# A change to a kernel

A Trainium2 kernel in Tile for eight cores. Each change is traced through the code before it is run; then its result is given, and at the end why.

## The inputs

From the reference program:

~~~python
D_MODEL = 1024
BATCH = 1
SEQ = 256
DEPTH = 1
HEAD_DIM = 128
H_DELTA = D_MODEL // HEAD_DIM
DK_DELTA = HEAD_DIM
DV_DELTA = HEAD_DIM
CONV_WIDTH = 4
CHUNK = 64
H_DIFF = D_MODEL // HEAD_DIM
DH_DIFF = HEAD_DIM // 2
DV_DIFF = HEAD_DIM
Q_BLOCK = 128
N_BUCKETS = 32
MAX_DISTANCE = 128
N_EXPERTS = 32
TOP_K = 4
D_FF = D_MODEL
SWIGLU_LIMIT = 7.0
SWIGLU_ALPHA = 1.702
EXPERT_BLOCK = 256
EPS = 1e-6
W_DELTA_QK = H_DELTA * DK_DELTA
W_DELTA_V = H_DELTA * DV_DELTA
W_DIFF_QK = H_DIFF * 2 * DH_DIFF
W_DIFF_V = H_DIFF * DV_DIFF
CONV_CH = 2 * W_DELTA_QK + W_DELTA_V
IN_SPLITS = (W_DELTA_QK, W_DELTA_QK, W_DELTA_V, W_DELTA_V, H_DELTA, H_DELTA,
             W_DIFF_QK, W_DIFF_QK, W_DIFF_V, D_MODEL, D_MODEL)
D_IN = sum(IN_SPLITS)
kernel_name = 'hybrid_gdn_diffattn_moe_block'
_drawn_inputs = setup_float32
def setup_float32(seed: int = 0) -> dict:
    key = jax.random.key(0)
    ks = jax.random.split(key, 24)
    def nrm(k, shape, scale):
        return scale * jax.random.normal(k, shape, jnp.float32)
    dt = jnp.exp(jax.random.uniform(ks[5], (DEPTH, H_DELTA), jnp.float32, math.log(1e-3), math.log(1e-1)))
    return {
        'x': nrm(ks[0], (BATCH, SEQ, D_MODEL), 1.0),
        'g_mix': 1.0 + nrm(ks[1], (DEPTH, D_MODEL), 0.02),
        'w_in': nrm(ks[2], (DEPTH, D_MODEL, D_IN), D_MODEL ** -0.5),
        'b_gate': nrm(ks[3], (DEPTH, 2, D_MODEL), 0.1),
        'conv_w': nrm(ks[4], (DEPTH, CONV_WIDTH, CONV_CH), CONV_WIDTH ** -0.5),
        'a_log': jnp.log(jax.random.uniform(ks[6], (DEPTH, H_DELTA), jnp.float32, 1.0, 16.0)),
        'dt_bias': dt + jnp.log(-jnp.expm1(-dt)),
        'g_delta_out': 1.0 + nrm(ks[7], (DEPTH, DV_DELTA), 0.02),
        'q_norm': 1.0 + nrm(ks[8], (DEPTH, DH_DIFF), 0.02),
        'k_norm': 1.0 + nrm(ks[9], (DEPTH, DH_DIFF), 0.02),
        'lambda_q1': nrm(ks[10], (DEPTH, DH_DIFF), 0.1),
        'lambda_k1': nrm(ks[11], (DEPTH, DH_DIFF), 0.1),
        'lambda_q2': nrm(ks[12], (DEPTH, DH_DIFF), 0.1),
        'lambda_k2': nrm(ks[13], (DEPTH, DH_DIFF), 0.1),
        'g_subln': 1.0 + nrm(ks[14], (DEPTH, DV_DIFF), 0.02),
        'rel_bias': nrm(ks[15], (N_BUCKETS, H_DIFF), 0.5),
        'w_o': nrm(ks[16], (DEPTH, D_MODEL, D_MODEL), D_MODEL ** -0.5),
        'g_ffn': 1.0 + nrm(ks[17], (DEPTH, D_MODEL), 0.02),
        'w_router': nrm(ks[18], (DEPTH, D_MODEL, N_EXPERTS), D_MODEL ** -0.5),
        'b_router': nrm(ks[19], (DEPTH, N_EXPERTS), 0.01),
        'w_up': nrm(ks[20], (DEPTH, N_EXPERTS, D_MODEL, 2 * D_FF), D_MODEL ** -0.5),
        'b_up': nrm(ks[21], (DEPTH, N_EXPERTS, 2 * D_FF), 0.02),
        'w_down': nrm(ks[22], (DEPTH, N_EXPERTS, D_FF, D_MODEL), D_FF ** -0.5),
        'b_down': nrm(ks[23], (DEPTH, N_EXPERTS, D_MODEL), 0.02),
    }
def setup_float32(seed=0):
    import zlib
    import numpy as np
    out = dict(_drawn_inputs(seed))
    spreads = {}
    factors = {'lambda_q1': 5.385, 'b_up': 5.65, 'b_down': 6.483, 'g_delta_out': 3.145}
    for name, (base, spread) in spreads.items():
        noise = np.random.default_rng([zlib.crc32(name.encode()), seed]).standard_normal(out[name].shape)
        drawn = base * np.exp(spread * noise) if base else spread * noise
        out[name] = __import__('jax').numpy.asarray(drawn.astype(out[name].dtype))
    for name, factor in factors.items():
        out[name] = (out[name] * factor).astype(out[name].dtype)
    return out
def setup_inputs():
    return {k: jnp.asarray(v).astype(jnp.bfloat16) for k, v in setup_float32(0).items()}
~~~

## The kernel

This version passes the check below. Parts that the changes do not touch are left out, as marked.

~~~python
from contextlib import ExitStack
import numpy as np
import ml_dtypes
import concourse.bass as bass
from concourse import mybir
BF = mybir.dt.bfloat16
HF = mybir.dt.float16
F32 = mybir.dt.float32
A = mybir.AluOpType
ACT = mybir.ActivationFunctionType
AX = mybir.AxisListType
ET = mybir.EngineType
EPS = 1e-6
ALL = [list(range(8))]
SEQ = ["m", "d", "m", "m", "b", "f", "d", "m", "b", "f", "d", "m", "f", "d", "m", "m", "r", "f", "f", "f",
 "mqfl", "mqfl", "mqvfl", "mvqfl", "mvqfgl", "mvqfg", "mvqfg", "mvqfg", "mvqfg", "mvqfgg", "mfgg", "mfgg", "mfgg", "mfgg", "fgg",
 "mf", "mf", "f", "m"]
CAP = 64
GATE = 23
NWARM = 12
def input_shard_spec():
    a = ("core_a", "core_b", "hbm")
    return {
        "w_up": (None, a, None, None),
        "w_down": (None, a, None, None),
        "b_up": (None, a, None),
        "b_down": (None, a, None),
        "w_o": (None, a, None),
        "a_log": (None, a),
        "dt_bias": (None, a),
        "rel_bias": (None, a),
    }
def _pack(cols):
    off, o = {}, 0
    for k, v in cols.items():
        off[k] = (o, o + v.shape[1])
        o += v.shape[1]
    return np.concatenate([np.asarray(v, np.float32) for v in cols.values()], 1).astype(np.float16), off
def _consts():
    i = np.arange(128)
    j, q = i[:, None], i[None, :]
    keep, mixc = {}, {}
    keep["ones"] = np.ones((128, 128))
    keep["su"] = (j < q).astype(np.float32)
    keep["sel16"] = (j % 16 == np.arange(16)[None, :]).astype(np.float32)
    for t in range(2):
        keep[f"selr{t}"] = (t * 16 + j % 16 == np.arange(32)[None, :]).astype(np.float32)
    keep["iota"] = np.broadcast_to(np.arange(1, CAP + 1)[None, :], (128, CAP))
    mixc["J"] = np.eye(128)[::-1]
    for n, s in enumerate([1, 2, 4, 8]):
        mixc[f"m{n}"] = -((j // (2 * s) == q // (2 * s)) & (j % (2 * s) < s) & (q % (2 * s) >= s)).astype(np.float32)
    mixc["tri"] = (j <= q).astype(np.float32)
    n = np.arange(256)
    nf = np.maximum(n, 1).astype(np.float32)
    large = 16 + (np.log(nf / np.float32(16)) / np.float32(np.log(8.0)) * np.float32(16)).astype(np.int32)
    bucket = np.where(n < 16, n, np.minimum(large, 31))
    oh = np.zeros((32, 384), np.float32)
    for m in range(256):
        oh[bucket[255 - m], m] = 1
    s4 = np.zeros((4, 4, CAP), np.float32)
    for k in range(4):
        s4[k, k, :] = 1
    bf = ml_dtypes.bfloat16
    return _pack(keep), _pack(mixc), oh.astype(bf), s4.reshape(4, 4 * CAP).astype(bf), np.eye(128).astype(np.float16)
def kernel(tc, ins, outs):
    nc = tc.nc
    V, S, T, G, SP = nc.vector, nc.scalar, nc.tensor, nc.gpsimd, nc.sync
    out = outs[0]
    (ck, koff), (cm, moff), coh, cs4, cid = _consts()
    h_k = nc.inline_tensor(ck, name="cst_k")
    h_m = nc.inline_tensor(cm, name="cst_m")
    h_oh = nc.inline_tensor(coh, name="cst_oh")
    h_s4 = nc.inline_tensor(cs4, name="cst_s4")
    h_id = nc.inline_tensor(cid, name="cst_id")
    def dep(a, b):
        tc.add_manual_dep(
            a.ins, b.ins.name,
            mybir.DependencyInfo(mybir.DependencyClass.Sync, mybir.DependencyReason.DATA), reason="order")
    with ExitStack() as st:
        cp = st.enter_context(tc.sbuf_pool(name="cp", bufs=1))
        wp = st.enter_context(tc.sbuf_pool(name="wp", bufs=28))
        cur = [cp]
        ps = st.enter_context(tc.psum_pool(name="ps", bufs=1))
        def sb(shape, dt, name, tag=None, bufs=None):
            return cur[0].tile(shape, dt, name=name, tag=tag or name, bufs=bufs)
        def x4(shape, dt, name):
            return cp.tile(shape, dt, name=name, tag="x4", bufs=2)
        def big(shape, dt, name):
            return wp.tile(shape, dt, name=name, tag="w")
        def bank(shape, dt, name, tag="b", bufs=8):
            return ps.tile(shape, dt, name=name, tag=tag, bufs=bufs)
        CK = sb([128, ck.shape[1]], HF, "CK")
        ident = sb([128, 128], HF, "ident")
        identb = sb([128, 128], BF, "identb")
        xo = sb([32, 1024], BF, "xo")
        bup = sb([128, 2048], BF, "bup")
        bdn = sb([4, 1024], BF, "bdn")
        s4 = sb([128, 4, CAP], BF, "s4")
        rowT = sb([128, 40], F32, "rowT")
        hgf = sb([128, 8, 128], F32, "hgf")
        hgb = hgf[:].rearrange("p a f -> p (a f)").bitcast(BF).rearrange("p (q t f) -> p q t f", q=4, t=2)
        hgw = sb([128, 2, 32], F32, "hgw")
        x2r = sb([128, 256], F32, "x2r")
        hrowf = sb([128, 128], F32, "hrowf")
        hrow = hrowf[:].bitcast(BF)
        wrow = sb([32, 32], F32, "wrow")
        wrg = sb([128, 8, 32], F32, "wrg")
        wr = sb([128, 8, 32], BF, "wr")
        epsT = sb([128, 1], F32, "epsT")
        gfk = sb([128, 8], BF, "gfk")
        ones = sb([128, 128], HF, "ones")
        br = sb([32, 32], BF, "br")
        mst = ExitStack()
        cur[0] = mst.enter_context(tc.sbuf_pool(name="mx", bufs=1))
        def ckc(n):
            a, b = koff[n]
            return CK[:, a:b]
        nm_ = cm.shape[1]
        CM = sb([128, nm_ + 5 * 128], HF, "CM")
        for n, o in (("tri1", 0), ("bd", 1), ("m4", 2), ("m5", 3), ("m6", 4)):
            moff[n] = (nm_ + o * 128, nm_ + o * 128 + 128)
        def cc(n):
            a, b = moff[n]
            return CM[:, a:b]
        def build_masks():
            G.memset(cc("tri1"), 1.0)
            G.memset(CM[:, nm_ + 128:], 0.0)
            for n, w, v in (("bd", 64, 1.0), ("m6", 64, -1.0), ("m5", 32, -1.0), ("m4", 16, -1.0)):
                for p in range(0, 128, 64 if n == "bd" else 2 * w):
                    c = moff[n][0] + p + (0 if n == "bd" else w)
                    G.memset(CM[p:p + w, c:c + w], v)
        triw = CM[:, moff["tri"][0]:moff["tri"][0] + 256]
        x_sb = x4([128, 2, 1024], BF, "x_sb")
        rows = sb([8, 128], BF, "rows")
        for t in range(2):
            SP.dma_start(out=x_sb[:, t, :], in_=ins["x"][0, t * 128:(t + 1) * 128, :])
        S.dma_start(out=ident[:], in_=h_id[:])
        S.dma_start(out=rows[0:8, :], in_=ins["g_mix"].rearrange("o (k c) -> (o k) c", k=8))
        pid = nc.partition_id()
        rowsB = sb([14, 128], BF, "rowsB")
        wib = [big([128, 2, 8, 128], BF, f"wi{i}") for i in range(5)]
        wi = [wib[i // 2][:, i % 2] for i in range(9)]
        offs = [1024, 0, 2048, 5136, 4112, 6160, 3072, 7184, 8208]
        w3 = ins["w_in"][0].rearrange("(k p) c -> p k c", p=128)
        wba = sb([128, 8, 16], BF, "wba")
        cw = ins["conv_w"][0]
        chain = []
        def load_wi(i):
            d = SP.dma_start(out=wi[i], in_=w3[:, :, bass.ds(pid * 128 + offs[i], 128)])
            if len(chain) >= 3:
                dep(d, chain[-3])
            chain.append(d)
        rowsC = sb([12, 128], BF, "rowsC")
        adt = sb([128, 2], BF, "adt")
        lmb = sb([1, 4, 64], BF, "lmb")
        rb = sb([32, 1], BF, "rb")
        oh = sb([32, 384], BF, "oh")
        wo = sb([128, 1024], BF, "wo")
        S.preload_act_table_set("natural_log_exp_and_others")
        load_wi(0)
        for g in (1, 0, 2):
            G.dma_start(out=rowsC[4 * g:4 + 4 * g, :], in_=cw[:, bass.ds(pid * 128 + g * 1024, 128)])
        SP.dma_start(out=wba[:], in_=w3[:, :, 4096:4112])
        G.dma_start(out=adt[:, 0:1], in_=ins["a_log"][:, :].partition_broadcast(128)[:, 0, :])
        G.dma_start(out=adt[:, 1:2], in_=ins["dt_bias"][:, :].partition_broadcast(128)[:, 0, :])
        SP.dma_start(out=CM[:, 0:nm_], in_=h_m[:])
        build_masks()
        G.dma_start(out=rb[:], in_=ins["rel_bias"][:, :])
        load_wi(3)
        G.dma_start(out=oh[:], in_=h_oh[:])
# ... lines 171 to 203 left out
        def wpiece(shape, name, i):
            if i < 28 or i >= 36:
                return wp.tile(shape, BF, name=name, tag="w")
            return sh["wp2"].tile(shape, BF, name=name, tag="w2")
# ... lines 208 to 231 left out
        def bulk_all(e):
            for _ in bulk(e):
                pass
# ... lines 235 to 240 left out
        qkg = sb([128, 2], F32, "qkg")
        gs8 = sb([128, 1], F32, "gs8")
        hT = x4([128, 8, 256], HF, "hT")
        ss = sb([128, 2], F32, "ss")
# ... lines 245 to 249 left out
        G1 = sb([128, 256], F32, "G1")
        G2 = sb([128, 256], F32, "G2")
        def f1(name, bufs=5):
            return sb([128, 256], F32, name, tag="f1", bufs=bufs)
        def sig_steps(o, z):
            S.activation(o, z, ACT.Exp, scale=-1.0)
            yield
            S.activation(o, o, ACT.Ln, bias=1.0)
            S.activation(o, o, ACT.Exp, scale=-1.0)
            yield
        def sig(o, z):
            for _ in sig_steps(o, z):
                pass
        def rsq(dst, src, scale):
            S.activation(dst, src, ACT.Ln, bias=epsT[:, 0:1], scale=scale)
            S.activation(dst, dst, ACT.Exp, scale=-0.5)
        def proj(dst, i):
            for k in range(8):
                T.matmul(dst, lhsT=wi[i][:, k, :], rhs=hT[:, k, :], start=(k == 0), stop=(k == 7))
                if k == 3:
                    yield
        def conv(g):
            pc = bank([128, 256], F32, f"pc{g}")
            for j in range(4):
                T.matmul(pc[:], lhsT=dg[:, g * 4 + j, :], rhs=xpad[:, g, j:j + 256], start=(j == 0), stop=(j == 3))
            return pc
        def ev(c, dst, src):
            if c == 0:
                V.tensor_copy(dst, src)
            else:
                S.copy(dst, src)
        def main():
# ... lines 282 to 294 left out
            for t in range(2):
                S.activation(jk[:], x_sb[:, t, :], ACT.Square, accum_out=ss[:, t:t + 1])
            rsq(rs[:], ss[:], 1.0 / 1024)
            for k in range(2):
# ... lines 299 to 325 left out
            V.tensor_scalar(zk[:], pc[:], -40.0, None, A.max)
            th = f1("thk")
            sig(th[:], zk[:])
            yield
            sk = f1("sk")
            V.tensor_tensor(sk[:], th[:], zk[:], A.mult)
            sq = sb([128, 256], BF, "sqk")
            S.activation(sq[:], sk[:], ACT.Square)
            pn = bank([128, 256], F32, "pnk")
            T.matmul(pn[:], lhsT=ones[:], rhs=sq[:], start=True, stop=True)
            yield
            rn = f1("rnk")
            rsq(rn[:], pn[:], 1.0)
            yield
            kn = sb([128, 256], HF, "kn")
            V.tensor_tensor(kn[:], sk[:], rn[:], A.mult)
            sh["kn"] = kn
            pkk = bank([128, 3, 128], F32, "pkk")
            T.matmul(pkk[:, 0:2, :], lhsT=kn[:, 0:128], rhs=kn[:], start=True, stop=True)
            T.matmul(pkk[:, 2, :], lhsT=kn[:, 128:256], rhs=kn[:, 128:256], start=True, stop=True)
            yield
            E = sh["E"]
            AT = sb([128, 3, 128], HF, "AT")
            V.tensor_tensor(AT[:], pkk[:], E[:], A.mult)
            sh["AT"] = AT
            ATm = sb([128, 7, 2, 128], HF, "ATm")
            for n in range(3):
                V.tensor_tensor(ATm[:, n], AT[:, 0:3:2, :], cc(f"m{n}").unsqueeze(1).to_broadcast([128, 2, 128]), A.mult)
            for n in range(3, 7):
                G.tensor_tensor(ATm[:, n], AT[:, 0:3:2, :], cc(f"m{n}").unsqueeze(1).to_broadcast([128, 2, 128]), A.mult)
            TTc, Tc = [None, None], [None, None]
            for c in range(2):
                pP = bank([128, 128], F32, f"pP0{c}")
                T.matmul(pP[:], lhsT=ident[:], rhs=ident[:], start=True, stop=False)
                T.matmul(pP[:], lhsT=ATm[:, 0, c, :], rhs=ident[:], start=False, stop=True)
                TTc[c] = sb([128, 128], HF, f"TT0{c}", tag=f"TT{c}", bufs=2)
                V.tensor_tensor(TTc[c][:], ident[:], ATm[:, 0, c, :], A.add)
                Tc[c] = sb([128, 128], HF, f"T0{c}", tag=f"T{c}", bufs=2)
                ev(c, Tc[c][:], pP[:])
            yield
            for n in range(1, 7):
                IP = [None, None]
                for c in range(2):
                    pP = bank([128, 128], F32, f"pP{n}{c}")
                    T.matmul(pP[:], lhsT=ident[:], rhs=ident[:], start=True, stop=False)
                    T.matmul(pP[:], lhsT=ATm[:, n, c, :], rhs=Tc[c][:], start=False, stop=True)
                    IP[c] = sb([128, 128], HF, f"IP{n}{c}", tag=f"IP{c}", bufs=2)
                    ev(c, IP[c][:], pP[:])
                yield
                for c in range(2):
                    p2 = bank([128, 2, 128], F32, f"pT{n}{c}")
                    if n < 6:
                        T.matmul(p2[:, 0, :], lhsT=TTc[c][:], rhs=IP[c][:], start=True, stop=True)
                        Tc[c] = sb([128, 128], HF, f"T{n}{c}", tag=f"T{c}", bufs=2)
                    T.matmul(p2[:, 1, :], lhsT=IP[c][:], rhs=TTc[c][:], start=True, stop=True)
                    TTc[c] = sb([128, 128], HF, f"TT{n}{c}", tag=f"TT{c}", bufs=2)
                    if n < 6:
                        ev(c, Tc[c][:], p2[:, 0, :])
                    ev(c, TTc[c][:], p2[:, 1, :])
                yield
            v2, nA, QKT = sh["v2"], sh["nA"], sh["QKT"]
            ww = sb([128, 2, 128], HF, "ww")
            BT = sb([128, 128], HF, "BT")
            pw1 = bank([128, 2, 128], F32, "pw1")
            T.matmul(pw1[:, 0, :], lhsT=TTc[0][:], rhs=v2[:, 0, :], start=True, stop=True)
            T.matmul(pw1[:, 1, :], lhsT=nA[:], rhs=TTc[1][:], start=True, stop=True)
            S.copy(BT[:], pw1[:, 1, :])
            V.tensor_copy(ww[:, 0, :], pw1[:, 0, :])
            pw2 = bank([128, 128], F32, "pw2")
            T.matmul(pw2[:], lhsT=TTc[1][:], rhs=v2[:, 1, :], start=True, stop=False)
            yield
            T.matmul(pw2[:], lhsT=BT[:], rhs=ww[:, 0, :], start=False, stop=True)
            V.tensor_copy(ww[:, 1, :], pw2[:])
            po = bank([128, 256], F32, "po")
            T.matmul(po[:], lhsT=ww[:, 0, :], rhs=QKT[:, 0:2, :], start=True, stop=False)
            yield
            T.matmul(po[:, 128:256], lhsT=ww[:, 1, :], rhs=QKT[:, 2, :], start=False, stop=True)
            so = sb([128, 256], BF, "so")
            S.activation(so[:], po[:], ACT.Square)
            og1 = f1("og1")
            V.tensor_tensor(og1[:], po[:], G1[:], A.mult)
            pno = bank([128, 256], F32, "pno")
            T.matmul(pno[:], lhsT=ones[:], rhs=so[:], start=True, stop=True)
            yield
            rno = f1("rno")
            rsq(rno[:], pno[:], 1.0 / 128)
            yield
            V.tensor_tensor(og1[:], og1[:], rno[:], A.mult)
            mixT = sb([128, 256], HF, "mixT")
            V.tensor_tensor(mixT[:], og1[:], sh["od"][:], A.add)
            part = x4([128, 2, 1024], HF, "part")
            for t in range(2):
                for h in range(2):
                    px = bank([128, 512], F32, f"px{t}{h}")
                    T.matmul(px[:], lhsT=mixT[:, t * 128:(t + 1) * 128], rhs=wo[:, h * 512:(h + 1) * 512], start=True, stop=True)
                    ev(h, part[:, t, h * 512:(h + 1) * 512], px[:])
            sh["part"] = part
        def decay():
            pba = bank([128, 2, 16], F32, "pba")
            for t in range(2):
                for k in range(8):
                    T.matmul(pba[:, t, :], lhsT=hT[:, k, t * 128:(t + 1) * 128], rhs=wba[:, k, :], start=(k == 0), stop=(k == 7))
            adf = sb([128, 2], F32, "adf")
            V.tensor_copy(adf[:], adt[:])
            ba = sb([128, 2, 2], F32, "ba")
            for t in range(2):
                V.tensor_scalar(ba[:, t, :].unsqueeze(2), pba[:, t].rearrange("p (b h) -> p b h", b=2)[:, :, bass.ds(pid, 1)], rs[:, t:t + 1], None, A.mult)
            beta = sb([128, 2], F32, "beta")
            av = sb([128, 2], F32, "av")
            nu = sb([128, 4], F32, "nu")
            gg = sb([128, 2], F32, "gg")
            ea = sb([128, 1], F32, "ea")
            S.activation(ea[:], adf[:, 0:1], ACT.Exp)
            V.tensor_scalar(av[:], ba[:, :, 1], adf[:, 1:2], None, A.add)
            V.tensor_scalar(nu[:, 2:4], ba[:, :, 0], -1.0, 40.0, A.mult, A.min)
            V.scalar_tensor_tensor(nu[:, 0:2], av[:], -1.0, av[:], A.mult, A.min)
            S.activation(nu[:], nu[:], ACT.Exp)
            S.activation(nu[:], nu[:], ACT.Ln, bias=1.0)
            S.activation(beta[:], nu[:, 2:4], ACT.Exp, scale=-1.0)
            yield
            V.scalar_tensor_tensor(gg[:], av[:], 0.0, nu[:, 0:2], A.max, A.add)
            V.tensor_scalar(gg[:], gg[:], ea[:, 0:1], -1.0, A.mult, A.mult)
            gh = sb([128, 2, 2], HF, "gh")
            V.tensor_copy(gh[:, 0, :], gg[:])
            V.tensor_tensor(gh[:, 1, :], gg[:], gh[:, 0, :], A.subtract)
            pg = bank([128, 260], F32, "pg")
            for i in range(2):
                T.matmul(pg[:, 0:256], lhsT=gh[:, i, 0:1].to_broadcast([128, 128]), rhs=triw[:], start=(i == 0), stop=False)
                T.matmul(pg[:, 128:256], lhsT=gh[:, i, 1:2].to_broadcast([128, 128]), rhs=triw[:, 0:128], start=False, stop=False)
            for i in range(2):
                T.matmul(pg[:, 256:257], lhsT=triw[:, 0:128], rhs=gh[:, i, 0:1], start=False, stop=False)
                T.matmul(pg[:, 257:258], lhsT=ones[:], rhs=gh[:, i, 0:1], start=False, stop=False)
                T.matmul(pg[:, 257:258], lhsT=triw[:, 0:128], rhs=gh[:, i, 1:2], start=False, stop=(i == 1))
            yield
            gcc = sb([128, 2], F32, "gcc")
            V.tensor_copy(gcc[:], pg[:, 256:258])
            E = sb([128, 3, 128], F32, "E")
            sh["E"] = E
            V.tensor_scalar(E[:, 0:2, :].rearrange("p a b -> p (a b)"), pg[:, 0:256], gcc[:, 0:1], 0.0, A.subtract, A.min)
            V.tensor_scalar(E[:, 2, :], pg[:, 128:256], gcc[:, 1:2], 0.0, A.subtract, A.min)
            S.activation(E[:], E[:], ACT.Exp)
            yield
            V.scalar_tensor_tensor(E[:, 0, :], E[:, 0, :], beta[:, 0:1], triw[:, 0:128], A.mult, A.mult)
            V.tensor_scalar(E[:, 1, :], E[:, 1, :], beta[:, 0:1], None, A.mult)
            V.scalar_tensor_tensor(E[:, 2, :], E[:, 2, :], beta[:, 1:2], triw[:, 0:128], A.mult, A.mult)
            yield
        def qch():
            pjq = bank([128, 256], F32, "pjq")
            yield from proj(pjq[:], 1)
            yield
            V.tensor_tensor(xpad[:, 0, 3:259], pjq[:], rsb[:], A.mult)
            pc = conv(0)
            yield
            z = f1("zq")
            V.tensor_scalar(z[:], pc[:], -40.0, None, A.max)
            th = f1("thq")
            yield from sig_steps(th[:], z[:])
            V.tensor_tensor(th[:], th[:], z[:], A.mult)
            sq = sb([128, 256], BF, "sqq")
            S.activation(sq[:], th[:], ACT.Square)
            yield
            pn = bank([128, 256], F32, "pnq")
            T.matmul(pn[:], lhsT=ones[:], rhs=sq[:], start=True, stop=True)
            rn = f1("rnq")
            rsq(rn[:], pn[:], 1.0)
            yield
            qn = sb([128, 256], HF, "qn")
            V.tensor_tensor(qn[:], th[:], rn[:], A.mult)
            yield
            pkq = bank([128, 3, 128], F32, "pkq")
            kn = sh["kn"]
            T.matmul(pkq[:, 0:2, :], lhsT=kn[:, 0:128], rhs=qn[:], start=True, stop=True)
            T.matmul(pkq[:, 2, :], lhsT=kn[:, 128:256], rhs=qn[:, 128:256], start=True, stop=True)
            yield
            QKT = sb([128, 3, 128], HF, "QKT")
            V.scalar_tensor_tensor(QKT[:], pkq[:], 128 ** -0.5, sh["E"][:], A.mult, A.mult)
            sh["QKT"] = QKT
        def vch():
            pj = bank([128, 256], F32, "pjv")
            yield from proj(pj[:], 2)
            yield
            V.tensor_tensor(xpad[:, 2, 3:259], pj[:], rsb[:], A.mult)
            pc = conv(2)
            yield
            z = f1("zv")
            V.tensor_scalar(z[:], pc[:], -40.0, None, A.max)
            th = f1("thv")
            yield from sig_steps(th[:], z[:])
            sv = sb([128, 256], HF, "sv")
            V.tensor_tensor(sv[:], th[:], z[:], A.mult)
            yield
            v2 = sb([128, 2, 128], HF, "v2")
            nA = sb([128, 128], HF, "nA")
            pv = bank([128, 3, 128], HF, "pv")
            for t in range(2):
                T.transpose(out=pv[:, t, :], in_=sv[:, t * 128:(t + 1) * 128], identity=ident[:])
            T.transpose(out=pv[:, 2, :], in_=sh["AT"][:, 1, :], identity=ident[:])
            yield
            V.tensor_copy(v2[:], pv[:, 0:2, :])
            S.activation(nA[:], pv[:, 2, :], ACT.Copy, scale=-1.0)
            sh["v2"], sh["nA"] = v2, nA
        def rowprep():
            prB = bank([128, 14], BF, "prB")
            T.transpose(out=prB[:], in_=rowsB[:], identity=identb[0:14, 0:14])
            V.tensor_copy(rowT[:, 20:34], prB[:])
            V.tensor_scalar(qkg[:, 0:1], rowT[:, 28:29], 0.125, None, A.mult)
            V.tensor_copy(qkg[:, 1:2], rowT[:, 29:30])
            V.tensor_scalar(gs8[:], rowT[:, 33:34], 0.8, None, A.mult)
            yield
        def bias():
            pf = bank([1, 384], F32, "pf")
            T.matmul(pf[:], lhsT=rb[:], rhs=oh[:], start=True, stop=True)
            yield
            fb = sb([1, 384], HF, "fb")
            V.tensor_copy(fb[:], pf[:])
            V.memset(fb[:, 256:384], -60000.0)
            Hk = sb([128, 256], HF, "Hk")
            src = fb[0:1, 0:256]
            src = bass.AP(src.tensor, src.offset, [list(src.ap[0]), [1, 128], [1, 256]])
            G.dma_start(out=Hk[:], in_=src)
            sh["Hk"] = Hk
        def lamb():
            lp = sb([1, 2, 64], F32, "lp")
            ld = sb([1, 2], F32, "ld")
            nl1 = sb([1, 1], F32, "nl1")
            nlam = sb([128, 1], F32, "nlam")
            sh["nlam"] = nlam
            V.tensor_tensor(lp[:], lmb[:, 0:2, :], lmb[:, 2:4, :], A.mult)
            V.tensor_reduce(ld[:], lp[:], AX.X, A.add)
            yield
            S.activation(ld[:], ld[:], ACT.Exp)
            yield
            V.tensor_scalar(nl1[:], ld[:, 0:1], ld[:, 1:2], 0.2, A.subtract, A.add)
            yield
            pl = bank([128, 2], F32, "pl")
            T.matmul(pl[:, 0:1], lhsT=onesf[0:1, :], rhs=nl1[:], start=True, stop=True)
            yield
            V.tensor_copy(nlam[:], pl[:, 0:1])
        def diff():
            qkd = sb([128, 2, 256], HF, "qkd")
            qks = sb([128, 2, 256], F32, "qks", tag="f2", bufs=3)
            sqd = sb([128, 2, 256], BF, "sqd")
            rnd = sb([128, 2, 256], F32, "rnd", tag="f2", bufs=3)
            for i, slot in ((1, 3), (0, 4)):
                pd = bank([128, 256], F32, f"pd{i}")
                yield from proj(pd[:], slot)
                yield
                V.tensor_tensor(qks[:, i, :], pd[:], rsb[:], A.mult)
                S.activation(sqd[:, i, :], qks[:, i, :], ACT.Square)
                yield
                pnd = bank([128, 256], F32, f"pnd{i}")
                T.matmul(pnd[:], lhsT=cc("bd"), rhs=sqd[:, i, :], start=True, stop=True)
                rsq(rnd[:, i, :], pnd[:], 1.0 / 64)
                yield
                V.scalar_tensor_tensor(qkd[:, i, :], qks[:, i, :], qkg[:, i:i + 1], rnd[:, i, :], A.mult, A.mult)
            Hk = sh["Hk"]
            mx = sb([128, 2, 2], F32, "mx")
            zs = sb([128, 2, 2], F32, "zs")
            P1 = sb([128, 2, 384], F32, "P1")
            vd = sb([128, 2, 128], HF, "vd")
            for m in range(2):
                pS = bank([128, 384], F32, f"pS{m}")
                T.matmul(pS[:, 0:128], lhsT=cc("J"), rhs=Hk[:, 128:256], start=True, stop=False)
                T.matmul(pS[:, 128:384], lhsT=cc("J"), rhs=Hk[:], start=False, stop=False)
                ms = slice(m * 64, m * 64 + 64)
                T.matmul(pS[:, 0:128], lhsT=qkd[ms, 0, 0:128], rhs=qkd[ms, 1, 0:128], start=False, stop=False)
                T.matmul(pS[:, 128:384], lhsT=qkd[ms, 0, 128:256], rhs=qkd[ms, 1, :], start=False, stop=True)
                yield
                for t, sl in enumerate([slice(0, 128), slice(128, 384)]):
                    V.tensor_reduce(mx[:, m, t:t + 1], pS[:, sl], AX.X, A.max, negate=True)
                yield
                for t, sl in enumerate([slice(0, 128), slice(128, 384)]):
                    S.activation(P1[:, m, sl], pS[:, sl], ACT.Exp, bias=mx[:, m, t:t + 1], accum_out=zs[:, m, t:t + 1])
            pvd = bank([128, 2, 128], F32, "pvd")
            for t in range(2):
                for k in range(8):
                    T.matmul(pvd[:, t, :], lhsT=hT[:, k, t * 128:(t + 1) * 128], rhs=wi[5][:, k, :], start=(k == 0), stop=(k == 7))
                yield
            for t in range(2):
                V.tensor_scalar(vd[:, t, :], pvd[:, t, :], rs[:, t:t + 1], None, A.mult)
            V.reciprocal(zs[:], zs[:])
            V.tensor_scalar(zs[:, 1, :], zs[:, 1, :], sh["nlam"][:, 0:1], -1.0, A.mult, A.mult)
            yield
            at = sb([128, 384], HF, "at")
            for t, sl in enumerate([slice(0, 128), slice(128, 384)]):
                G.tensor_scalar(P1[:, 1, sl], P1[:, 1, sl], zs[:, 1, t:t + 1], None, A.mult)
            yield
            for t, sl in enumerate([slice(0, 128), slice(128, 384)]):
                V.scalar_tensor_tensor(at[:, sl], P1[:, 0, sl], zs[:, 0, t:t + 1], P1[:, 1, sl], A.mult, A.add)
            yield
            pat = bank([128, 3, 128], HF, "pat")
            for i in range(3):
                T.transpose(out=pat[:, i, :], in_=at[:, i * 128:(i + 1) * 128], identity=ident[:])
            yield
            atT = sb([128, 3, 128], HF, "atT")
            S.copy(atT[:], pat[:])
            yield
            pod = bank([128, 256], F32, "pod")
            T.matmul(pod[:], lhsT=vd[:, 0, :], rhs=atT[:, 0:2, :], start=True, stop=False)
            T.matmul(pod[:, 128:256], lhsT=vd[:, 1, :], rhs=atT[:, 2, :], start=False, stop=True)
            sod = sb([128, 256], BF, "sod")
            S.activation(sod[:], pod[:], ACT.Square)
            od = sb([128, 256], F32, "od")
            V.tensor_tensor(od[:], pod[:], G2[:], A.mult)
            yield
            pnod = bank([128, 256], F32, "pnod")
            T.matmul(pnod[:], lhsT=ones[:], rhs=sod[:], start=True, stop=True)
            rod = f1("rod")
            rsq(rod[:], pnod[:], 1.0 / 128)
            yield
            V.tensor_tensor(od[:], od[:], rod[:], A.mult)
            sh["od"] = od
        def gates():
            sg = sb([128, 3, 256], F32, "sg")
            za = sb([128, 256], F32, "za")
            for q in (2, 0, 1):
                pz = bank([128, 256], F32, f"pz{q}")
                yield from proj(pz[:], 6 + q)
                yield
                if q == 0:
                    V.tensor_tensor(za[:], pz[:], rsb[:], A.mult)
                    V.tensor_scalar(sg[:, 0, :], za[:], -40.0, None, A.max)
                else:
                    V.tensor_tensor(sg[:, q, :], pz[:], rsb[:], A.mult)
                    V.tensor_scalar(sg[:, q, :], sg[:, q, :], rowT[:, 29 + q:30 + q], -40.0, A.add, A.max)
                yield
                if q == 2:
                    yield from sig_steps(sg[:, q, :], sg[:, q, :])
                    V.tensor_scalar(G2[:], sg[:, 2, :], gs8[:, 0:1], None, A.mult)
            S.activation(sg[:, 0:2, :], sg[:, 0:2, :], ACT.Exp, scale=-1.0)
            yield
            S.activation(sg[:, 0:2, :], sg[:, 0:2, :], ACT.Ln, bias=1.0)
            yield
            V.tensor_tensor(sg[:, 1, :], sg[:, 0, :], sg[:, 1, :], A.add)
            S.activation(sg[:, 1, :], sg[:, 1, :], ACT.Exp, scale=-1.0)
            yield
            V.scalar_tensor_tensor(G1[:], za[:], rowT[:, 32:33], sg[:, 1, :], A.mult, A.mult)
        def warm():
            while True:
                pw = bank([128, 512], F32, "pw")
                T.matmul(pw[:], lhsT=ident[:], rhs=CM[:, 0:512], start=True, stop=True)
                yield
        with tc.manual_schedule(engines={ET.PE, ET.DVE, ET.Activation}):
            m = main()
            wm = warm()
            ch = {"d": decay(), "q": qch(), "v": vch(), "r": rowprep(), "b": bias(), "f": diff(), "g": gates(), "l": lamb()}
            def run(seq):
                for c in seq:
                    if c == "m":
                        next(m, None)
                    elif c == "w":
                        next(wm)
                    else:
                        next(ch[c], "end")
            for seq in SEQ:
                run(seq)
            for g in [*ch.values(), m]:
                for _ in g:
                    pass
        part = sh["part"]
        mst.close()
        cur[0] = st.enter_context(tc.sbuf_pool(name="moe", bufs=1, reuse_waits="tile"))
        sh["wp2"] = st.enter_context(tc.sbuf_pool(name="wp2", bufs=8, reuse_waits="tile"))
        G.tensor_tensor(wrg[:], wr[:], gfk[:].unsqueeze(2).to_broadcast([128, 8, 32]), A.mult)
        recv = x4([128, 2, 1024], HF, "recv")
        with tc.collective(replica_groups=ALL, shared_outs=[recv[:]], sems=1) as c:
            inc = c.remote_dma_broadcast_einops(recv[:], part[:], remote_sem=c.sems[0],
                                                rearrange="R (S p) t f -> S (R p) t f", sizes={"p": 16})
            c.wait_inc(c.sems[0], inc, acquire=[recv[:]])
        with tc.manual_schedule(engines={ET.PE, ET.DVE, ET.Activation}):
            pxt = bank([128, 8, 2, 16], F32, "pxt")
            pxr = bank([128, 256], F32, "pxr")
            for k in range(8):
                T.matmul(pxt[:, k], lhsT=xo[:, k::8], rhs=ident[0:32, 0:32], start=(k == 0), stop=False)
            for q in range(4):
                T.matmul(pxr[q * 32:q * 32 + 32, :], lhsT=ident[0:32, 0:32], rhs=xo[:, q * 256:(q + 1) * 256], start=True, stop=False)
            for k in range(8):
                for t in range(2):
                    T.matmul(pxt[:, k, t, :], lhsT=recv[:, t, k::8], rhs=ckc("sel16"), start=False, stop=(k == 7 and t == 1))
            x2T = sb([128, 8, 32], F32, "x2T")
            pxv = pxt[:].rearrange("p k t q -> p k (t q)")
            V.tensor_copy(x2T[:], pxv)
            sqx = sb([128, 8, 32], BF, "sqx")
            S.activation(sqx[:], pxv, ACT.Square)
            for t in range(2):
                for q in range(4):
                    T.matmul(pxr[q * 32:q * 32 + 32, :], lhsT=ckc(f"selr{t}"), rhs=recv[:, t, q * 256:(q + 1) * 256], start=False, stop=(t == 1))
            pss = bank([128, 2], F32, "pss")
            plg = bank([32, 64], F32, "plg")
            def logits(ks):
                for k in ks:
                    T.matmul(plg[:, 0:32], lhsT=x2T[:, k, :], rhs=wrg[:, k, :], start=(k == 0), stop=(k == 7))
            for k in range(8):
                for q in range(4):
                    T.matmul(pss[q * 32:q * 32 + 32, 0:1], lhsT=sqx[:, k, :], rhs=ones[:, 0:1], start=(k == 0), stop=(k == 7))
            logits(range(8))
            for i in range(NWARM):
                pw = bank([128, 512], F32, f"warm{i}") if i == 0 else pw
                T.matmul(pw[:], lhsT=identb[:], rhs=bup[:, 0:512], start=True, stop=True)
            rr = sb([128, 1], F32, "rr")
            S.activation(rr[:], pss[:, 0:1], ACT.Ln, bias=epsT[:, 0:1], scale=1.0 / 1024)
            S.activation(rr[:], rr[:], ACT.Exp, scale=-0.5)
            S.activation(hrow[:, 0:256], pxr[:], ACT.Copy, scale=rr[:, 0:1])
            lg = sb([32, 32], F32, "lg")
            V.scalar_tensor_tensor(lg[:], plg[:, 0:32], rr[0:32, 0:1], br[:], A.mult, A.add)
            mx8 = sb([32, 8], F32, "mx8")
            V.max(mx8[:], lg[:])
            nm = sb([32, 1], F32, "nm")
            V.tensor_scalar(nm[:], mx8[:, 0:1], -1.0, None, A.mult)
            V.memset(mx8[:, 4:8], 3e38)
            lr = sb([32, 32], F32, "lr")
            V.match_replace(lr[:], mx8[:], lg[:], -3e38)
            ex = sb([32, 32], F32, "ex")
            S.activation(ex[:], lg[:], ACT.Exp, bias=nm[:, 0:1])
            tdum = sb([1, 1], F32, "tdum")
            S.activation(tdum[:], nm[0:1, 0:1], ACT.Tanh)
            esum = sb([32, 1], F32, "esum")
            V.scalar_tensor_tensor(ex[:], lr[:], -2.9e38, ex[:], A.is_lt, A.mult, accum_out=esum[:])
            V.reciprocal(esum[:], esum[:])
            wlast = V.tensor_scalar(wrow[:], ex[:], esum[:, 0:1], None, A.mult)
            V.tensor_copy(x2r[:], pxr[:])
        n0 = len(chain)
        for _ in b2:
            pass
        bulk_all(2)
        with tc.collective(replica_groups=ALL, shared_outs=[hgf[:], hgw[:]], sems=2) as c:
            inc = c.remote_dma_broadcast_einops(hgf[:], hrowf[:], remote_sem=c.sems[0],
                                                repeat="R (a p) f -> S (R p) a f", sizes={"p": 16})
            incw = c.remote_dma_broadcast_einops(hgw[:], wrow[:], remote_sem=c.sems[1],
                                                 repeat="R (t p) f -> S (R p) t f", sizes={"p": 16})
            c.wait_inc(c.sems[0], inc, acquire=[hgf[:]])
            c.wait_inc(c.sems[1], incw, acquire=[hgw[:]])
        wl = sb([128, 2, 4], F32, "wl")
        mk = sb([128, 2, 4], BF, "mk")
        ppos = bank([128, 3, 4], F32, "ppos")
        posm = sb([128, 2, 4], F32, "posm")
        Pm = sb([128, 2, 4, CAP], BF, "Pm")
        Pw = sb([128, 2, 4, 2, CAP], BF, "Pw")
        xsT = sb([128, 8, 4, CAP], BF, "xsT")
        cnt = sb([1, 5], mybir.dt.int32, "cnt")
        part2 = x4([128, 2, 2, 512], BF, "part2")
        PwT = sb([128, 4, 256], BF, "PwT")
        def combine_weights():
            for t in range(2):
                for e in range(4):
                    V.tensor_scalar(Pw[:, t, e], ckc("iota").unsqueeze(1).to_broadcast([128, 2, CAP]), posm[:, t, e:e + 1],
                                    wl[:, t, e:e + 1], A.is_equal, A.mult)
            pPw = bank([128, 4, 256], BF, "pPw")
            for e in range(4):
                for t in range(2):
                    T.transpose(out=pPw[:, e, t * 128:(t + 1) * 128], in_=Pw[:, t, e, :, :].rearrange("p a b -> p (a b)"), identity=identb[:])
            S.copy(PwT[:], pPw[:])
            wlb = sb([128, 2, 4], BF, "wlb")
            V.tensor_copy(wlb[:], wl[:])
            pwl = bank([4, 256], BF, "pwl")
            for t in range(2):
                T.transpose(out=pwl[:, t * 128:(t + 1) * 128], in_=wlb[:, t, :], identity=identb[:])
            wlT = sb([4, 256], BF, "wlT")
            V.tensor_copy(wlT[:], pwl[:])
            return wlT
        def bias_down(wlT):
            for t in range(2):
                for b in range(2):
                    acc[t][b] = bank([128, 512], F32, f"acc{t}{b}")
                    T.matmul(acc[t][b][:], lhsT=wlT[:, t * 128:(t + 1) * 128], rhs=bdn[:, b * 512:(b + 1) * 512], start=True, stop=False)
        def overflow(e, j, wuo, wdo, bks):
            n = f"{e}{j}"
            po = sb([128, 2], F32, "po" + n, tag="o_po")
            V.tensor_scalar(po[:], posm[:, :, e], -float(CAP * j), None, A.add)
            pm = sb([128, 2, 2, CAP], BF, "pm" + n, tag="o_pm")
            for t in range(2):
                V.tensor_scalar(pm[:, 0, t], ckc("iota"), po[:, t:t + 1], None, A.is_equal)
                V.tensor_scalar(pm[:, 1, t], ckc("iota"), po[:, t:t + 1], wl[:, t, e:e + 1], A.is_equal, A.mult)
            px = bks[0][:].rearrange("p (k c) -> p k c", k=8)
# ... lines 800 to 840 left out
        def all_overflow():
            engs = (ET.PE, ET.DVE, ET.Activation, ET.SP)
            cntv = nc.values_load(cnt[0:1, 4:5], engines=engs, min_val=0, max_val=256)
            with tc.If(cntv > CAP, preferred_fallthrough_block=False):
                bks = [bank([128, 512], F32, f"obk{i}") for i in range(3)]
                wuo = [wp.tile([128, 4, 512], BF, name=f"wuo{i}", tag="w") for i in range(8)]
                wdo = [wp.tile([128, 2, 1024], BF, name=f"wdo{i}", tag="w") for i in range(4)]
# ... lines 848 to 875 left out
        def up_el(e, pr):
            pu = pus[e, pr]
            gm = sb([128, 256], F32, f"gm{e}{pr}", tag="gm", bufs=2)
            lc = sb([128, 256], F32, f"lc{e}{pr}", tag="lc", bufs=2)
            tg = sb([128, 256], F32, f"tg{e}{pr}", tag="tg", bufs=2)
            ac = sb([128, 256], BF, f"ac{e}{pr}", tag="ac", bufs=2)
            V.tensor_scalar(gm[:], pu[:, 0::2], 7.0, None, A.min)
            S.activation(tg[:], gm[:], ACT.Tanh, scale=0.851)
            V.tensor_scalar(lc[:], pu[:, 1::2], -7.0, 7.0, A.max, A.min)
            V.scalar_tensor_tensor(lc[:], lc[:], 1.0, gm[:], A.add, A.mult)
            V.scalar_tensor_tensor(ac[:], tg[:], 1.0, lc[:], A.add, A.mult)
            acs[e, pr] = ac
        def tr(e, pr):
            pat = bank([128, 2, 128], F32, f"paT{e}{pr}")
            for j in range(2):
                for h in range(2):
                    c = j * 128 + h * 64
                    T.matmul(pat[h * 64:h * 64 + 64, j, :], lhsT=acs[e, pr][:, c:c + 64], rhs=identb[:], start=True, stop=True)
            S.copy(actT[e][:, pr * 2:pr * 2 + 2, :], pat[:])
# ... lines 895 to 908 left out
        def comb(e):
            for t in range(2):
                for b in range(2):
                    T.matmul(acc[t][b][:], lhsT=PwT[b * 64:b * 64 + 64, e, t * 128:(t + 1) * 128], rhs=yes[e][b * 64:b * 64 + 64, :],
                             start=False, stop=(e == 3))
# ... lines 914 to 994 left out
~~~

## The check

Each version is built for the chip and then run in the instruction-level simulator with its race detector on. The run must end, and the outputs must be finite and agree with the reference within bounds. A version can fail by a data race, a semaphore race, a deadlock, NaN or inf, wrong values, a read of memory that it has not written, or a refusal by the build. The simulator fills memory that was never written with NaN and refuses most reads of bytes that still belong to an earlier tile. Tile gives a tile its slot at its first write; tiles of one tag take their slots in the order in which the code first writes them, while other ready work may be reordered; a deadlock over slots is found when the kernel is built.

## Change 1, to the kernel above

~~~diff
--- before.py
+++ after.py
@@ -13,7 +13,7 @@
 EPS = 1e-6
 ALL = [list(range(8))]
 SEQ = ["m", "d", "m", "m", "b", "f", "d", "m", "b", "f", "d", "m", "f", "d", "m", "m", "r", "f", "f", "f",
- "mqfl", "mqfl", "mqvfl", "mvqfl", "mvqfgl", "mvqfg", "mvqfg", "mvqfg", "mvqfg", "mvqfgg", "mfgg", "mfgg", "mfgg", "mfgg", "fgg",
+ "mqfl", "mqfl", "mqvfgl", "mvqfgl", "mvqfgl", "mvqfg", "mvqfg", "mvqfgg", "mvqfgg", "mvqfgg", "mvqfgg", "mvqfg", "mfg", "mf", "f",
  "mf", "mf", "f", "m"]
 CAP = 64
 GATE = 23
@@ -474,15 +474,17 @@
             yield from proj(pjq[:], 1)
             yield
             V.tensor_tensor(xpad[:, 0, 3:259], pjq[:], rsb[:], A.mult)
+            yield
             pc = conv(0)
             yield
             z = f1("zq")
             V.tensor_scalar(z[:], pc[:], -40.0, None, A.max)
             th = f1("thq")
             yield from sig_steps(th[:], z[:])
-            V.tensor_tensor(th[:], th[:], z[:], A.mult)
+            G.tensor_tensor(th[:], th[:], z[:], A.mult)
             sq = sb([128, 256], BF, "sqq")
-            S.activation(sq[:], th[:], ACT.Square)
+            G.tensor_tensor(sq[:], th[:], th[:], A.mult)
+            yield
             yield
             pn = bank([128, 256], F32, "pnq")
             T.matmul(pn[:], lhsT=ones[:], rhs=sq[:], start=True, stop=True)
@@ -505,6 +507,7 @@
             yield from proj(pj[:], 2)
             yield
             V.tensor_tensor(xpad[:, 2, 3:259], pj[:], rsb[:], A.mult)
+            yield
             pc = conv(2)
             yield
             z = f1("zv")
@@ -512,7 +515,8 @@
             th = f1("thv")
             yield from sig_steps(th[:], z[:])
             sv = sb([128, 256], HF, "sv")
-            V.tensor_tensor(sv[:], th[:], z[:], A.mult)
+            G.tensor_tensor(sv[:], th[:], z[:], A.mult)
+            yield
             yield
             v2 = sb([128, 2, 128], HF, "v2")
             nA = sb([128, 128], HF, "nA")
@@ -651,7 +655,7 @@
                 yield
                 if q == 2:
                     yield from sig_steps(sg[:, q, :], sg[:, q, :])
-                    V.tensor_scalar(G2[:], sg[:, 2, :], gs8[:, 0:1], None, A.mult)
+                    G.tensor_scalar(G2[:], sg[:, 2, :], gs8[:, 0:1], None, A.mult)
             S.activation(sg[:, 0:2, :], sg[:, 0:2, :], ACT.Exp, scale=-1.0)
             yield
             S.activation(sg[:, 0:2, :], sg[:, 0:2, :], ACT.Ln, bias=1.0)
~~~

### Trace

1. The diff, in order.
 - `SEQ`: lines 3 to 14 of the second part are reordered. `g` starts two lines earlier, and `q` and `v` get two more turns each.
 - `qch`: a yield after the `xpad[:, 0, 3:259]` write. `th*z` and `th*th` move to `G` (tiles `thq`, `zq`, `sqq`). One yield is added after them.
 - `vch`: a yield after the `xpad[:, 2, ...]` write. `sv` is produced on `G`, with an extra yield.
 - `gates`: `G2` is produced on `G` from `sg[:, 2, :]` and `gs8`.
 - No semaphore, shape, tag or buffer count changes.

2. Turns of the new `SEQ`. The untouched head gives m 7, d 4, b 2, f 6, r 1. Call the following strings L1, L2 and so on.
 - L1 to L12 each hold one m, one q and one f: m8 to m19, q1 to q12, f7 to f18. L3 to L12 hold v1 to v10.
 - L3 to L7 hold g1 to g5, L8 to L11 hold g6 to g13, L12 holds g14 and L13 g15.
 - L13 is m20, f19. L14 is m21, f20. L15 is f21. Then come m22 f22, m23 f23, f24, m24.
 - The old list also totals 24 m and 24 f, so those two chains keep their number of turns.

3. Does `qch` finish in 12 turns? q1 half of proj, q2 the rest, q3 `xpad`, q4 `conv(0)`, q5 clamp and Exp, q6 Ln and Exp, q7 the two `G` products, q8 empty, q9 `pnq` and `rnq`, q10 `qn`, q11 `pkq`, q12 `QKT`. It ends in L12 by setting `sh["QKT"]`. Before the change this was q10 in L10.

4. `vch`: v1, v2 proj, v3 `xpad`, v4 `conv(2)`, v5 Exp, v6 Ln and Exp, v7 `sv` on `G`, v8 empty, v9 transposes, v10 `v2` and `nA`. It also ends in L12.

5. Does `main` ask for `sh["v2"]`, `sh["nA"]` or `sh["QKT"]` before they exist? Let P be the number of yields of `main` before the printed `V.tensor_scalar(zk[:], ...)`.
 - The printed turns after that are: `thk`; `sk`; `rnk`; `kn` and `pkk`; `AT`/`ATm`; twelve for n=1..6. So `v2, nA, QKT = sh[...]` is turn P+18.
 - L12 runs its `m` (m19) before `v` and `q`, so turn P+18 must be at least m20, meaning P of 2 or more.
 - Those lines of `main` are partly left out. They hold the k projection, and `proj` alone yields once. P of 1 would make the final part turn m23 and leave m24 idle. P of 2 makes it exactly m24, the last entry. A k chain built like `qch` before the change (mid-proj yield, yield after proj, yield after conv) gives 3.
 - The printed lines favour P of 2 or more, though the bound is not proved. This remains the one open dependence.

6. Other handoffs. `sh["kn"]` is set at turn P+4 and read at q11 in L11, after m18. `sh["AT"]` is set at P+5 and read at v9, also in L11. Old reads were in L9 after m16, so the new reads are later. `sh["E"]` is set at d3 and finished at d4, both in the unchanged head.

7. `gates` in turns: g1, g2 proj of slot 8; g3 clamp; g4, g5 sigmoid; g6 `G2` and half of the next proj; g7, g8; g9 to g11 for q=1; g12 Exp; g13 Ln; g14 add and Exp; g15 `G1`. So 15 turns suffice, and the old 17 had two idle.
 - `G1` is read in `main` at turn P+20. With P of at least 1 that is m21 or later, after g15 in L13.
 - `G2` is read at f20 in L14, and was written at g6 in L8.
 - `gs8` and `rowT` come from `rowprep`, whose single turn is in the head. `rsb` was already read at f3 in the head.
 - g1 now reads `wi[8]` two lines earlier. Its load is among left-out lines. The first gate matmul follows the reading of other `wi` slots, and a late DMA only holds it.

8. `diff`: counting gives `Hk` at f9, `nlam` at f15, `od` complete at f22. `lamb` finishes at l5 in L5, before f15 in L9. `od` is read in turn P+22, which is m23 or later, after f22.

9. Can the `f1` tag, five slots, lock up? New first writes after the k chain: `zq`, `thq` (q5, L5), `zv`, `thv` (v5, L7), `rnq` (q9, L9), `rod` (f21), `og1`, `rno`. At L9 the live ones are at most `thq` and `rnq` plus whatever v holds: `zq` ends at q7 in L7, and `zv`, `thv` end at v7 in L9. Even all five together fit. `thq` and `rnq` end at q10, before `rod`. Later there are three at most. The k tiles are last read at P+4, long before L5 under small P. No cycle.

10. Can the eight PSUM slots of tag `b` lock up now that `g` overlaps `q`, `v` and `l`? Tiles live across turns: `pjq` q1 to q3, `pcq` q4 to q5, `pkq` q11 to q12; `pjv`, `pcv`, `pv` likewise one at a time; one `pd`/`pS`/`pvd`/`pat` for f; one `pz`; `pl` for L4 to L5. That is five. In the Neumann turns `main` reads each bank in the turn that writes it, holding one. Late `main` holds up to two with q, v and g gone. Seven at most, so every wanted bank has earlier readers.

11. Are the new `G` operands legal? `th`, `z`, `sq`, `sv`, `sg`, `gs8` and `G2` are all SBUF tiles. The PSUM bank `pc` is still read only by `V`. The Trainium skill's PSUM page bars GpSimd from PSUM, and nothing here crosses it. `gs8[:, 0:1]` is a `[128,1]` pointer scalar, as with the existing `G.tensor_scalar` on `P1`.

12. Two neighbouring Pool products: the first writes `thq`, the second reads it. The GPSIMD page warns about a Pool instruction reading partitions that a different core wrote. Here each core reads its own 16 partitions elementwise, and Tile tracks the tile dependence besides.

13. Do cross-engine edges close? Exp on `S` writes `th` before `G` reads it; `G` writes `sqq` before `T` reads it in q9 and `thq` before `V` reads it at q10. `sv` goes to `T.transpose` at v9. `G2` goes to `V` at f20. `G` reads `sg[:, 2]` while `V` writes `sg[:, 0]` and `sg[:, 1]`, disjoint columns. These are all tile accesses under Tile's own semaphores; the manual schedule fixes only PE, DVE and Activation order.

14. Values: `sqq` was `ACT.Square` to bf16 and is now an fp32 product rounded to bf16, the same figure. With z clamped at -40, `th` stays finite.

15. Weighing. Operand, slot, bank and data order checks close. The riskiest access is `main` fetching `sh["QKT"]` and `sh["v2"]`, now set after m19. It is closed by the turn count if `main` yields at least twice before `zk`, which the final `"m"` entry supports. The forecast is a pass, with the remaining doubt on those left-out yields.

Verdict before the run: it passes the check (chance of passing: 90 in 100).

### Result

The version passed the check.

## Why change 1 passed

A near version read memory that it had not written, or went out of bounds:

~~~text
concourse.bass_interp.WorkerFailure: Worker process crashed during simulation: 1 (exit code 1), 2 (exit code 1), 3 (exit code 1), 4 (exit code 1), 5 (exit code 1), 6 (exit code 1), 7 (exit code 1), 8 (exit code 1)
Worker 1 raised RuntimeError: Attempt to read data for sbuf tensor G1_264 (id: 76) accessed memory that's uninitialized
(The other workers' errors are in this exception's `raised`, and on stderr.)
~~~

From that version to this one:

~~~diff
--- before.py
+++ after.py
@@ -14,5 +14,5 @@
 ALL = [list(range(8))]
 SEQ = ["m", "d", "m", "m", "b", "f", "d", "m", "b", "f", "d", "m", "f", "d", "m", "m", "r", "f", "f", "f",
- "mqfl", "mqfl", "mqvfgl", "mvqfgl", "mvqfgl", "mvqfg", "mvqfg", "mvqfgg", "mvqfgg", "mvqfgg", "mvqfgg", "mvqfg", "mf", "mf", "f",
+ "mqfl", "mqfl", "mqvfgl", "mvqfgl", "mvqfgl", "mvqfg", "mvqfg", "mvqfgg", "mvqfgg", "mvqfgg", "mvqfgg", "mvqfg", "mfg", "mf", "f",
  "mf", "mf", "f", "m"]
 CAP = 64
~~~

The place where the near version broke is the turn count of `gates()`. Each of its three rounds yields three times, `sig_steps` adds two more yields for `q == 2`, and three follow the loop. That makes 14 yields, so the write of `G1[:]` belongs to the fifteenth turn.

The new `SEQ` gives `g` five single turns, four pairs, one in the last `"mvqfg"` and one in `"mfg"`, 15 in all. `main()` reads `G1` in `V.tensor_tensor(og1[:], po[:], G1[:], A.mult)`, its turn P+20, where P counts its yields before `zk`. The m of `"mfg"` is m20, so with P at least 1 the read comes after the write.

The near version had `"mf"` there and so 14 turns. The write was left for the draining loop after `SEQ`, and the scheduled read had no earlier writer to wait for. Its message, `sbuf tensor G1_264` "accessed memory that's uninitialized", names that tile. The rule comes from the code and the message: a chain must reach its write before the consumer's turn, because draining comes too late.

On a chip. No chip run of this version is shown, and a pass in the simulator leaves that open.

The trace in hindsight. Step 7 decided it: 15 turns needed, `g15` in L13, `G1` read at P+20.

Step 1 is false in "lines 3 to 14 of the second part are reordered": line 15 changes too, from `"fgg"` to `"f"`.

Step 5 rested on left-out lines of `main`. `v2` and `nA` are fetched at P+18 and are set after m19, so the pass settles P of at least 2. The near failure needs the `G1` read inside `SEQ`, so P is at most 4. Step 15 ranked `QKT` and `v2` as riskiest. The near run shows that `g`, which like `q` and `v` has no spare turn, was a risk too.

To carry over. When a change reorders a hand-written turn list for generators, count each generator's yields against its turns, and place its last write before the turn of the consumer that reads it, since a final draining loop comes too late.
